# A change to a kernel

A Trainium2 kernel in raw Bass. Each change is traced through the code before it is run; then its result is given, and at the end why.

## The inputs

From the reference program:

~~~python
D_MODEL = 1024
BATCH = 1
SEQ = 256
DEPTH = 1
EPS = 1e-6
GDN_HEADS = 4
GDN_DK = 128
GDN_DV = 128
CONV_K = 4
CHUNK = 64
SWA_HEADS = 8
SWA_DH = 64
DILATED_BRANCHES = ((128, 1), (512, 4), (2048, 16))
SWA_BLOCK = 128
REL_BUCKETS = 32
REL_MAX_DIST = 2048
N_EXPERTS = 32
TOP_K = 4
D_FF = D_MODEL
SWIGLU_LIMIT = 7.0
SWIGLU_ALPHA = 1.702
MOE_BLOCK = 256
IN_WIDTHS = (GDN_HEADS * GDN_DK, GDN_HEADS * GDN_DK, GDN_HEADS * GDN_DV, GDN_HEADS * GDN_DV,
             GDN_HEADS, GDN_HEADS, SWA_HEADS * SWA_DH, SWA_HEADS * SWA_DH, SWA_HEADS * SWA_DH)
IN_DIM = sum(IN_WIDTHS)
CONV_DIM = 2 * GDN_HEADS * GDN_DK + GDN_HEADS * GDN_DV
MIX_WIDTH = GDN_HEADS * GDN_DV + SWA_HEADS * SWA_DH
kernel_name = 'hymba_gdn_dilated_swa_moe'
_drawn_inputs = setup_inputs
def setup_inputs(seed: int = 0) -> dict:
    key = jax.random.key(seed)
    ks = jax.random.split(key, 18)
    f32 = jnp.float32
    L = DEPTH
    nrm = jax.random.normal
    dt = jnp.exp(jax.random.uniform(ks[5], (L, GDN_HEADS), f32, math.log(1e-3), math.log(1e-1)))
    return {
        'x': nrm(ks[0], (BATCH, SEQ, D_MODEL), f32),
        'norm1_w': 1.0 + 0.05 * nrm(ks[1], (L, D_MODEL), f32),
        'w_in': nrm(ks[2], (L, D_MODEL, IN_DIM), f32) * D_MODEL ** -0.5,
        'conv_w': nrm(ks[3], (L, CONV_K, CONV_DIM), f32) * CONV_K ** -0.5,
        'a_log': jnp.log(jax.random.uniform(ks[4], (L, GDN_HEADS), f32, 1.0, 16.0)),
        'dt_bias': dt + jnp.log(-jnp.expm1(-dt)),
        'gdn_norm_w': 1.0 + 0.05 * nrm(ks[6], (L, GDN_DV), f32),
        'q_norm_w': 1.0 + 0.05 * nrm(ks[7], (L, SWA_DH), f32),
        'k_norm_w': 1.0 + 0.05 * nrm(ks[8], (L, SWA_DH), f32),
        'rel_bias': 0.5 * nrm(ks[9], (REL_BUCKETS, SWA_HEADS), f32),
        'w_out': nrm(ks[10], (L, MIX_WIDTH, D_MODEL), f32) * MIX_WIDTH ** -0.5,
        'norm2_w': 1.0 + 0.05 * nrm(ks[11], (L, D_MODEL), f32),
        'w_router': nrm(ks[12], (L, D_MODEL, N_EXPERTS), f32) * D_MODEL ** -0.5,
        'b_router': 0.01 * nrm(ks[13], (L, N_EXPERTS), f32),
        'w_gate_up': nrm(ks[14], (L, N_EXPERTS, D_MODEL, 2 * D_FF), f32) * D_MODEL ** -0.5,
        'b_gate_up': 0.01 * nrm(ks[15], (L, N_EXPERTS, 2 * D_FF), f32),
        'w_down': nrm(ks[16], (L, N_EXPERTS, D_FF, D_MODEL), f32) * D_FF ** -0.5,
        'b_down': 0.01 * nrm(ks[17], (L, N_EXPERTS, D_MODEL), f32),
    }
def setup_inputs(seed=0):
    import zlib
    import numpy as np
    out = dict(_drawn_inputs(seed))
    spreads = {}
    factors = {'k_norm_w': 4.171, 'b_gate_up': 8.0, 'b_down': 8.0}
    for name, (base, spread) in spreads.items():
        noise = np.random.default_rng([zlib.crc32(name.encode()), seed]).standard_normal(out[name].shape)
        drawn = base * np.exp(spread * noise) if base else spread * noise
        out[name] = __import__('jax').numpy.asarray(drawn.astype(out[name].dtype))
    for name, factor in factors.items():
        out[name] = (out[name] * factor).astype(out[name].dtype)
    return out
~~~

## The kernel

This version passes the check below. Parts that the changes do not touch are left out, as marked.

~~~python
import math
from contextlib import ExitStack
import concourse.bass as bass
import numpy as np
from concourse import mybir
ALU = mybir.AluOpType
ACT = mybir.ActivationFunctionType
AX_X = mybir.AxisListType.X
F32 = mybir.dt.float32
I32 = mybir.dt.int32
U32 = mybir.dt.uint32
P = 128
EPS = 1e-6
HG, DK = 4, 128
# ... lines 15 to 18 left out
N_EXP, TOP_K = 32, 4
LIMIT, ALPHA = 7.0, 1.702
FINE_BLOCKS = 10
LATE_BLOCKS, LAST_ORDER = 20, 24
SLOTS = 64
# ... lines 24 to 65 left out
GDN_SEQ = [(t, s) for kind, t, s in ORDER if kind == "gdn"]
# ... lines 67 to 70 left out
class Tally:
    def __init__(self, eng, sem):
        self.eng, self.sem, self.n = eng, sem, 0
    def mark(self, ins):
        ins.then_inc(self.sem, 1)
        self.n += 1
    def step(self, ins):
        self.mark(ins)
        self.eng.wait_ge(self.sem, self.n)
def hybrid_layer(nc, x, norm1_w, w_in, conv_w, a_log, dt_bias, gdn_norm_w, q_norm_w, k_norm_w,
                 rel_bias, w_out, norm2_w, w_router, b_router, w_gate_up, b_gate_up, w_down,
                 b_down, dist_table, out):
    S, D = x.shape[1], x.shape[2]
    T = S // P
    KT = D // P
# ... lines 86 to 88 left out
    MAXB = N_EXP + (S * TOP_K - N_EXP) // SLOTS + 1
# ... lines 90 to 92 left out
    with ExitStack() as ctx:
        def sb(name, shape, dt=F32):
            return ctx.enter_context(nc.sbuf_tensor(name, shape, dt))
        def sem(name):
            return ctx.enter_context(nc.semaphore(name))
        SLOT = 2048
        ZPAD, ZSWA, MATS = 12 * (S + 4), 3 * T * 512, 6 * 512
        store = sb("store", [P, 4 * SLOT + ZPAD + ZSWA + MATS + 12 * SLOT])
        REST = 4 * SLOT + ZPAD + ZSWA + MATS
# ... lines 102 to 118 stand in the diff
        ones = sb("ones", [P, P])
# ... lines 120 to 143 stand in the diff
        junk = bias[:].rearrange("p h s -> p (h s)").rearrange("p (t d) -> p t d", t=T)
# ... lines 145 to 151 stand in the diff
                    G=a1m[:, 2 * t], H=a1m[:, 2 * t + 1], I=zswa[:, t], V=zswa[:, 2 + t])
               for t in range(T)]
        cw_rows = mats[0:CONV_K * 12, 5, 0:P]
        fdist = pt[0:HS, 0, 0:TW]
# ... lines 156 to 171 stand in the diff
        GB = qk[:, 2, 256 + T * MAXB:256 + 2 * T * MAXB].rearrange("p (t b) -> p t b", t=T)
        r3 = qk[:, 3]
        tables = store[0:N_EXP, REST - 1024:REST - 512]
        top = [r3[:, 16 * t:16 * t + 8] for t in range(T)]
        lg = [r3[:, 32 + 40 * t:32 + 40 * t + N_EXP + 4] for t in range(T)]
        left = [r3[:, 112 + 40 * t:112 + 40 * t + N_EXP + 4] for t in range(T)]
        ex = [r3[:, 192 + 32 * t:224 + 32 * t] for t in range(T)]
        gone = [r3[:, 256 + 32 * t:288 + 32 * t] for t in range(T)]
        mask = [r3[:, 384 + 32 * t:416 + 32 * t] for t in range(T)]
        rm = [RM[:, t, 0:N_EXP] for t in range(T)]
        gates = [GB[:, t, 0:N_EXP] for t in range(T)]
        share = [r3[:, 320 + 32 * t:352 + 32 * t] for t in range(T)]
        gates4 = [r3[:, P * t:P * (t + 1)] for t in range(T)]
# ... lines 185 to 191 stand in the diff
        ld_x = [sem(f"ld_x{t}") for t in range(T)]
        ld_nrows, ld_w2p, ld_ba, ld_small, ld_rel = (
            sem(n) for n in ("ld_nrows", "ld_w2p", "ld_ba", "ld_small", "ld_rel"))
        ld_win = [sem(f"ld_win{i}") for i in range(4)]
        ld_wout, ld_wr, ld_moe = sem("ld_wout"), sem("ld_wr"), sem("ld_moe")
        ld_tile = [sem(f"ld_tile{i}") for i in range(6)]
# ... lines 198 to 201 left out
        dve_step, act_step, pool_step = sem("dve_step"), sem("act_step"), sem("pool_step")
# ... lines 203 to 208 left out
        gc_psum, gcrow_psum, gap_ready, e_ready = (
            sem(n) for n in ("gc_psum", "gcrow_psum", "gap_ready", "e_ready"))
        swa_sq, swa_ss, swa_root, swa_normed = sem("swa_sq"), sem("swa_ss"), sem("swa_root"), sem("swa_normed")
        qkT_psum = sem("qkT_psum")
        conv_ready, silu_ready, gsilu = sem("conv_ready"), sem("silu_ready"), sem("gsilu")
        l2_sq, l2_psum, l2_root, l2_done = sem("l2_sq"), sem("l2_psum"), sem("l2_root"), sem("l2_done")
# ... lines 215 to 222 stand in the diff
            sem(n) for n in ("cnt_psum", "nb_ready", "end_psum", "rank_psum", "rt_psum", "rt_ready", "tab_psum",
                             "tab_ready"))
        w_used = sem("w_used")
        wgu_used, wdn_used = sem("wgu_used"), sem("wdn_used")
        g_min, sig_ready, act_ready, actT_psum, actT_ready = (
            sem(n) for n in ("g_min", "sig_ready", "act_ready", "actT_psum", "actT_ready"))
# ... lines 229 to 237 stand in the diff
        PIECES = [512, 0, 1024, C_SWA, C_SWA + 512, C_SWA + 1024, C_GATE]
        CONV_AT = {1: 4, 2: 6, 3: 0, 4: 2, 5: 8, 6: 10}
        H_BANK = [0, 1, 5, 6]
        L2_SQ = [sc[:, 0], sc[:, 1], a1m[:, 2], a1m[:, 3]]
        L2_BANK = [2, 3, 0, 1]
        def slot_at(slot, odd=0):
# ... lines 244 to 248 left out
        def piece(j):
            at = slot_at(2 * (j % 4))
# ... lines 251 to 253 left out
        def wide(cols, n):
# ... lines 255 to 260 stand in the diff
                src = w_gate_up[0][e_ap, half * 4 * P:(half + 1) * 4 * P, :]
                return src.rearrange("a (p m i) n -> p m (a i n)", p=P, m=2)[:, m]
            half = tile - 4
            src = w_down[0][e_ap, half * 4 * P:(half + 1) * 4 * P, :]
            return src.rearrange("a (p c) n -> p (a c n)", p=P)
        def tile_dst(tile, odd=0):
            return store[:, bass.ds(slot_at(2 * tile, odd), 2 * SLOT)]
# ... lines 268 to 273 left out
        def _(sp):
# ... lines 275 to 319 left out
            def load_down(m, e, off):
                for hf in range(2):
                    sp.wait_ge(wdn_used, 2 * m + (2 * off + hf - 1))
                    sp.dma_start(tile_dst(4 + hf), expert_tile(bass.ds(e, 1), 4 + hf)).then_inc(ld_tile[4 + hf], 16)
            def load_early(m):
                for i in range(4):
                    sp.wait_ge(wgu_used, 4 * m + i - 3)
# ... lines 327 to 336 stand in the diff
                    if half == down_at:
                        load_down(m, e, off)
                    if whole:
                        sp.wait_ge(wgu_used, 4 * m + (4 * off + 2 * half - 2))
                        sp.wait_ge(ld_tile[2 * half], 16 * m + (16 * off + 16))
# ... lines 342 to 385 left out
        def _(pool):
# ... lines 387 to 395 left out
            c.mark(pool.affine_select(ident[:], ident[:], [[-1, P]], ALU.not_equal, 1.0, base=0,
                                      channel_multiplier=1))
            c.mark(pool.memset(zpad[:, :, 0:CONV_K - 1], 0.0))
            c.mark(pool.affine_select(ucum[:], ones[:], [[1, P]], ALU.is_ge, 0.0, base=0,
# ... lines 400 to 406 stand in the diff
            c.mark(pool.iota(col[:, 8:9], [[0, 1]], base=0, channel_multiplier=1,
                             allow_small_or_imprecise_dtypes=True))
            c.mark(pool.iota(parity[:].rearrange("p (h o) -> p h o", o=2), [[0, MAXB // 2], [1, 2]], base=0,
                             channel_multiplier=0))
# ... lines 411 to 423 left out
            for u in range(2 * T):
                pool.wait_ge(z_evac, evacuated(u + 7))
                if u < 2:
                    pool.wait_ge(l2_psum, u + 1)
# ... lines 428 to 433 stand in the diff
            act.dma_start(nrows[KT:2 * KT, :], norm2_w.rearrange("a (k p) -> (a k) p", p=P)).then_inc(ld_nrows, 16)
# ... lines 435 to 524 left out
            for u in range(4):
                act.wait_ge(l2_psum, u + 1)
                q = u >= 2
                st.mark(act.activation(a1m[:, u], bank[L2_BANK[u]][:], ACT.Ln, bias=col[:, 1:2] if q else col[:, 0:1],
                                       scale=float(DK) if q else 1.0))
            act.wait_ge(act_step, st.n)
            for u in range(4):
                lr.mark(act.activation(a1m[:, u], a1m[:, u], ACT.Exp, scale=-0.5))
            evac(6)
# ... lines 534 to 544 stand in the diff
                if t:
                    act.wait_ge(lg_psum, t)
                hl.mark(act.copy(hnT[:, 0:4], heads(bank[2 * t][:])))
            def h_sums(t):
                square_half(t, 0)
                st.step(act.activation(nrm[:, 0, 4 + t:5 + t], nrm[:, 0, 2 * t:2 * t + 1], ACT.Identity,
                                       bias=col[:, 0:1], scale=1.0 / D))
                h_left(t)
# ... lines 553 to 561 stand in the diff
            def fetch_table(func):
                st.step(act.activation(nrm[:, 0, 8:9], col[:, 2:3], func))
            for kind, a, s in ORDER:
# ... lines 565 to 597 left out
                elif kind == "T":
                    act.wait_ge(pt_psum, a + 1)
                    if a >= 2:
                        act.wait_ge(o_psum, a - 1)
# ... lines 602 to 616 stand in the diff
                act.activation(sg, gt, ACT.Sigmoid, scale=ALPHA).then_inc(sig_ready, 1)
# ... lines 618 to 645 stand in the diff
            output(two_less, bank[7])
            output(two_less + 1, bank[5])
            for t in range(T):
                act.wait_ge(acc_done, 2 * t + 2)
                act.copy(hx[:, t, 512:D], bank[2 * t + 1][:]).then_inc(out_right, 1)
# ... lines 651 to 653 left out
        def _(dve):
# ... lines 655 to 671 left out
            Tally(dve, w12_ready).step(dve.tensor_copy(w12[:], bank[4][:, 0:2 * KT]))
# ... lines 673 to 679 stand in the diff
            Tally(dve, ba_fold).mark(dve.reduce_sum(
# ... lines 681 to 776 left out
            def place(t):
# ... lines 778 to 784 stand in the diff
                st.step(dve.reduce_sum(nrm[:, 7, 2 + t:3 + t], share[t], AX_X))
# ... lines 786 to 788 left out
            for kind, a, s in ORDER:
# ... lines 790 to 838 left out
                        st.step(dve.tensor_copy(m["D"], X[:]))
# ... lines 840 to 844 left out
                        st.step(dve.tensor_copy(m["D"], Y[:]))
# ... lines 846 to 851 left out
                        gdn.mark(dve.tensor_copy(m["D"], Y[:]))
                    elif s == "K":
                        st.step(dve.tensor_tensor(heads(m["I"]), heads(Y[:]), wide(gd[:, 10, t], P), ALU.mult))
# ... lines 855 to 862 left out
                            st.mark(dve.tensor_tensor(heads(m["I"]), heads(Y[:]), wide(gd[:, 8, t], P), ALU.mult))
# ... lines 864 to 869 left out
                            gdn.mark(dve.tensor_copy(m["D"], X[:]))
                        else:
                            st.step(dve.tensor_tensor(heads(m["F"]), heads(Y[:]), wide(gd[:, 7, t], P), ALU.mult))
                            gdn.mark(dve.tensor_tensor(m["D"], X[:], m["F"], ALU.add))
# ... lines 874 to 880 left out
                        st.step(dve.tensor_tensor(heads(m["D"]), heads(m["D"]), wide(nrm[:, 6, 4 * t:4 * t + 4], P),
                                                  ALU.mult))
                        gdn.mark(dve.tensor_tensor(m["D"], m["D"], gate[:, t], ALU.mult))
# ... lines 884 to 913 left out
                else:
# ... lines 915 to 917 left out
                    else:
                        orr.mark(dve.tensor_copy(mix_swa[:, 2 * g:2 * g + 2, 0:P],
# ... lines 920 to 925 stand in the diff
            place(1)
            w2_wide = w2p[:].rearrange("p (h i) -> p i h", i=4).unsqueeze(3).to_broadcast([P, 4, 2, SLOTS])
            def turned_rows():
                return dve.tensor_tensor(xgT.rearrange("p (i h s) -> p i h s", i=4, h=2),
                                         bank[6][:].rearrange("p (i h s) -> p i h s", i=4, h=2), w2_wide, ALU.mult)
            dve.wait_ge(ld_w2p, 16)
# ... lines 932 to 946 stand in the diff
                dve.wait_ge(wgu_used, 4 * b + 4)
                dve.tensor_scalar(gt, bank[4][:], LIMIT, None, ALU.min).then_inc(g_min, 1)
                dve.tensor_scalar(up, bank[5][:], LIMIT, -LIMIT, ALU.min, ALU.max).then_inc(up_step, 1)
                dve.wait_ge(up_step, 2 * b + 1)
                dve.wait_ge(g_min, b + 1)
                dve.scalar_tensor_tensor(out=up, in0=up, scalar=1.0, in1=gt, op0=ALU.add,
                                         op1=ALU.mult).then_inc(up_step, 1)
                if not last:
                    dve.tensor_copy(oh_cur, oh4[:, bass.ds(b + 1, 1)].to_broadcast([P, SLOTS])
                                    ).then_inc(oh_ready, 1)
                dve.wait_ge(up_step, 2 * b + 2)
# ... lines 958 to 983 stand in the diff
            st.step(dve.tensor_scalar(oh, iota_b[:], beg, None, ALU.is_ge))
# ... lines 985 to 987 left out
            tr.mark(dve.tensor_scalar(nbl[0:1, MAXB:MAXB + 1], bank[4][0:1, 4:5], float(N_EXP), None, ALU.add))
# ... lines 989 to 1000 stand in the diff
                "p (t b) -> p t b", t=T)[:, :, more_b]))
# ... lines 1002 to 1007 stand in the diff
            expert_block(two_less + 1, last=True)
            for t in range(T):
                dve.wait_ge(acc_done, 2 * t + 1)
                dve.tensor_copy(hx[:, t, 0:512], bank[2 * t][:]).then_inc(out_left, 1)
        @block.tensor
        def _(pe):
# ... lines 1014 to 1160 left out
            def ranks(t):
                pe.wait_ge(mask_ready, t + 1)
                ins = mm(bank[1][:, 32 * t:32 * t + N_EXP], ustr[:], mask[t], start=t == 0, stop=True,
                         skip_group_check=True)
                if t == 0:
# ... lines 1166 to 1174 stand in the diff
                    halved = ("y", a, None) in ORDER
# ... lines 1176 to 1330 left out
            turn(3)
# ... lines 1332 to 1351 stand in the diff
                    for hf in range(2):
                        last = mm(bank[2 * t + hf][:], turned[SLOTS * hf:SLOTS * (hf + 1), t * P:(t + 1) * P],
                                  yb[SLOTS * hf:SLOTS * (hf + 1), :], start=first, stop=False,
                                  skip_group_check=True)
# ... lines 1356 to 1364 stand in the diff
                Tally(pe, gT_psum).mark(ins)
# ... lines 1366 to 1368 left out
                pe.wait_ge(nb_ready, 1)
# ... lines 1370 to 1380 stand in the diff
                    mm(bank[5][:, c], rmT[:, t], oh, start=True, stop=False)
                    mm(bank[5][:, c], ones[0:N_EXP, :], ohr, start=False, stop=True)
                    mm(bank[5][:, 128 + t * MAXB:128 + (t + 1) * MAXB], gT[t][0:N_EXP, :], oh,
# ... lines 1384 to 1390 stand in the diff
                    pe.wait_ge(ld_moe, 16 * 6)
# ... lines 1392 to 1396 left out
                for k in range(KT):
# ... lines 1398 to 1401 left out
                    if k == 0:
                        pe.wait_ge(xgT_ready, b + 1)
                    c = (k % 4) * P + (k // 4) * SLOTS
                    for dst, hf, c0 in order:
                        ins = mm(dst[SLOTS * hf:SLOTS * (hf + 1), :], xgT[:, c:c + SLOTS],
# ... lines 1407 to 1412 stand in the diff
                    ins = tp(dst[:, t * P:(t + 1) * P], SG[:, t, :], ident[:])
                ins.then_inc(SGT_psum, 1)
            def turn_act(b):
                pe.wait_ge(act_ready, b + 1)
# ... lines 1417 to 1430 stand in the diff
                last = last_at is not None
                dst, turned = (bank[5], actT_last) if last else (bank[7], actT)
                at = last_at if last else slot_at(8)
# ... lines 1434 to 1438 left out
                for f in range(4 * half, 4 * half + 4):
# ... lines 1440 to 1445 left out
                    for hf in range(2):
# ... lines 1447 to 1461 stand in the diff
                combine()
                rest(b)
            def last_two(b, odd):
                gate_up(b, odd, tiled=FINE_BLOCKS + 2)
                pe.wait_ge(y_ready, b)
# ... lines 1467 to 1475 left out
                pe.wait_ge(y_ready, b + 1)
                combine()
                down(b + 1, 1, last_at=slot_at(0, odd))
                pe.wait_ge(SGT_ready, b + 2)
# ... lines 1480 to 1489 stand in the diff
            three_less = pe.value_load(nbl[0:1, MAXB + 2:MAXB + 3], min_val=N_EXP - 3, max_val=NB_MAX - 3)
# ... lines 1491 to 1520 left out
~~~

## The check

Each version is built for the chip and then run in the instruction-level simulator with its race detector on. The run must end, and the outputs must be finite and agree with the reference within bounds. A version can fail by a data race, a semaphore race, a deadlock, NaN or inf, wrong values, a read of memory that it has not written, or a refusal by the build. The simulator fills memory that was never written with NaN and refuses most reads of bytes that still belong to an earlier tile.

## Change 1, to the kernel above

~~~diff
--- before.py
+++ after.py
@@ -102,17 +102,18 @@
         END = REST + 8 * SLOT
         SIDE = END + 2 * SLOT
         assert ZPAD + ZSWA + MATS >= 4 * SLOT + 1024
-        hx = sb("hx", [P, T, D])
-        arena1 = sb("arena1", [P, T, D])
+        flow = sb("flow", [P, T * D + 2 * SLOT + T * D + 12 * S])
+        arena1 = flow[:, 0:T * D].rearrange("p (t d) -> p t d", t=T)
+        extra = flow[:, T * D:T * D + 2 * SLOT]
+        hx = flow[:, T * D + 2 * SLOT:2 * T * D + 2 * SLOT].rearrange("p (t d) -> p t d", t=T)
         arena2 = store[:, END:END + KT * S].rearrange("p (k s) -> p k s", k=KT)
         zswa = store[:, 4 * SLOT + ZPAD:4 * SLOT + ZPAD + ZSWA].rearrange("p (u n) -> p u n", n=512)
         qkT = sb("qkT", [P, 2, HS // 2, S])
         zpad = store[:, 4 * SLOT:4 * SLOT + ZPAD].rearrange("p (c s) -> p c s", c=12)
-        conv = sb("conv", [P, 12, S])
+        conv = flow[:, 2 * T * D + 2 * SLOT:].rearrange("p (c s) -> p c s", c=12)
         bias = store[:, SIDE:SIDE + SLOT].rearrange("p (h s) -> p h s", h=HS)
         gate = store[:, SIDE + SLOT:SIDE + SLOT + D].rearrange("p (t n) -> p t n", t=T)
         sc = store[:, SIDE + SLOT + D:SIDE + 2 * SLOT].rearrange("p (g n) -> p g n", g=2)
-        extra = sb("extra", [P, 2 * SLOT])
         pt = extra[:, 0:D].rearrange("p (g n) -> p g n", g=2)
         mats = store[:, REST - MATS:REST].rearrange("p (m n) -> p m n", n=512)
         ident = sb("ident", [P, P])
@@ -120,24 +121,25 @@
         ucum = sb("ucum", [P, P])
         ustr = sb("ustr", [P, P])
         m_in, m_out, m_tri = (gate[:, 1, P * i:P * (i + 1)] for i in range(3))
-        slot2 = sb("slot2", [P, 2, SLOTS])
+        iota_p = sb("iota_p", [P, P])
         rep4 = sb("rep4", [N_EXP, P])
         iota_b = sb("iota_b", [N_EXP, MAXB])
         col = sb("col", [P, 64])
         gd = sb("gd", [P, 12, T, HG])
         wba = gate[:, 0, S:S + KT * N_EXP].rearrange("p (k n) -> p k n", k=KT)
         brt = sb("brt", [P, N_EXP])
-        own = sb("own", [N_EXP, MAXB])
         oh4 = sb("oh4", [P, MAXB])
         cw = sb("cw", [P, CONV_K, 12])
-        nrows = sb("nrows", [2 * KT, P])
+        rows_sel = sb("rows_sel", [P, P])
+        nrows = rows_sel[0:2 * KT, :]
         w12 = sb("w12", [P, 2 * KT])
         w2p = sb("w2p", [P, KT])
         nrm = sb("nrm", [P, 8, 32])
         rel = sb("rel", [REL_BUCKETS + 1, HS])
         parity = sb("parity", [1, MAXB], I32)
         nbl = sb("nbl", [1, 64], I32)
-        hn = arena1
+        win_at = sb("win_at", [1, MAXB], I32)
+        squares = arena1
         xnT = arena2
         hnT = conv[:, 0:HG].rearrange("p c s -> p (c s)").rearrange("p (k n) -> p k n", n=P)
         diag = [sc[:, t, 0:P] for t in range(T)]
@@ -145,7 +147,7 @@
         baT, fold = gate[:, 0, 0:S], nrm[:, 7, 16:16 + 2 * HG]
         mix_gdn, mix_swa = conv[:, HG:2 * HG], conv[:, 2 * HG:3 * HG]
         ug = arena1[:, 0, :].rearrange("p (t n) -> p t n", t=T)
-        a1m = arena1[:].rearrange("p t d -> p (t d)").rearrange("p (m n) -> p m n", n=512)
+        a1m = flow[:, 0:T * D].rearrange("p (m n) -> p m n", n=512)
         zpm = store[:, 4 * SLOT:4 * SLOT + 6 * 512].rearrange("p (m n) -> p m n", n=512)
         MAT = [dict(N=mats[:, 3 * t + 0], L=mats[:, 3 * t + 1], A=mats[:, 3 * t + 2],
                     D=zpm[:, 3 * t + 0], E=zpm[:, 3 * t + 1], F=zpm[:, 3 * t + 2],
@@ -156,16 +158,17 @@
         dtab = pt[0:REL_BUCKETS + 1, 1, 0:TW]
         wout = store[:, REST + 4 * SLOT:REST + 8 * SLOT].rearrange("p (k n) -> p k n", n=D)
         bgu = store[:, REST - 512:REST]
-        cv = conv[:].rearrange("p c s -> p (c s)").rearrange("p (m n) -> p m n", n=512)
-        xg, xgT, gt, up, sg, actT = (cv[:, m] for m in range(6))
+        cv = flow[:, 2 * T * D + 2 * SLOT:].rearrange("p (m n) -> p m n", n=512)
+        pad, xgT, gt, up, sg, actT = (cv[:, m] for m in range(6))
         qk = qkT[:].rearrange("p a b s -> p (a b s)").rearrange("p (m n) -> p m n", n=512)
-        actT_last, SGT_last = xg, xgT[:, 0:S]
+        actT_last, SGT_last = pad, xgT[:, 0:S]
         yb = qk[:, 0]
         wr = yb[:, 0:KT * N_EXP].rearrange("p (k e) -> p k e", e=N_EXP)
         bdn = store[:, REST - 1024:REST - 512]
-        xg_rows = xg.rearrange("q (p i) -> q i p", i=4)
         SGT = qk[:, 1, 0:S]
         SEL = qk[:, 1, S:S + T * SLOTS].rearrange("p (t s) -> p t s", t=T)
+        chosen = [qk[:, 1, S:S + P], rows_sel[:]]
+        chosen_end = [gt[:, S * t:S * (t + 1)] for t in range(T)]
         oh_cur = qk[:, 1, S + T * SLOTS:S + T * SLOTS + SLOTS]
         SG = qk[:, 2, 0:T * 2 * SLOTS].rearrange("p (t s) -> p t s", t=T)
         RM = qk[:, 2, 256:256 + T * MAXB].rearrange("p (t b) -> p t b", t=T)
@@ -185,7 +188,12 @@
         oh, ohr, since = (tables[:, 64 * i:64 * i + MAXB] for i in range(3))
         gT = [conv[:, HG + t, 0:P] for t in range(T)]
         rmT = conv[0:N_EXP, HG + T:HG + 2 * T, 0:P]
-        more, end, beg = (col[0:N_EXP, c:c + 1] for c in (24, 25, 26))
+        more, end, beg, cnt, extra_at = (col[0:N_EXP, c:c + 1] for c in (24, 25, 26, 27, 28))
+        minus_one = col[0:N_EXP, 3:4]
+        within, beyond = (tables[:, 192 + P * i:192 + P * (i + 1)] for i in range(2))
+        win_of, jump = r3[:, 448:480], r3[:, 480:512]
+        at = [left[t][:, 0:N_EXP] for t in range(T)]
+        pos4 = nrm[:, 7, 8:16]
         bank = [ctx.enter_context(nc.psum_tensor(f"bank{i}", [P, 512], F32)) for i in range(8)]
         swa_s = [bank[5], bank[6]]
         fd_dram = nc.dram_tensor("bias_by_distance", [HS, P, TW], F32, kind="Internal").ap()
@@ -215,8 +223,8 @@
         gdn_psum, gdn_dve, gdn_act = sem("gdn_psum"), sem("gdn_dve"), sem("gdn_act")
         s_psum, s_max, p_exp, p_ready, pt_psum, pt_ready, o_psum, o_ready = (
             sem(n) for n in ("s_psum", "s_max", "p_exp", "p_ready", "pt_psum", "pt_ready", "o_psum", "o_ready"))
-        h_psum, h_ready, h_sq, h_rstd, hn_ready, hT_psum, hT_left, hT_right = (
-            sem(n) for n in ("h_psum", "h_ready", "h_sq", "h_rstd", "hn_ready", "hT_psum", "hT_left", "hT_right"))
+        h_psum, h_ready, h_sq, h_rstd, hT_psum, hT_left, hT_right = (
+            sem(n) for n in ("h_psum", "h_ready", "h_sq", "h_rstd", "hT_psum", "hT_left", "hT_right"))
         lg_psum, lg_max, lg_exp, mask_ready, gates_ready, gT_psum, gT_ready = (
             sem(n) for n in ("lg_psum", "lg_max", "lg_exp", "mask_ready", "gates_ready", "gT_psum", "gT_ready"))
         cnt_psum, nb_ready, end_psum, rank_psum, rt_psum, rt_ready, tab_psum, tab_ready = (
@@ -229,9 +237,11 @@
         nbl_psum, rmT_ready, gT_made = sem("nbl_psum"), sem("rmT_ready"), sem("gT_made")
         S_ready, SG_ready, oh_ready, SGT_psum, SGT_ready = (
             sem(n) for n in ("S_ready", "SG_ready", "oh_ready", "SGT_psum", "SGT_ready"))
-        xg_psum, xg_ready, xgT_psum, xgT_ready, y_ready, acc_done, out_ready = (
-            sem(n) for n in ("xg_psum", "xg_ready", "xgT_psum", "xgT_ready", "y_ready", "acc_done",
-                             "out_ready"))
+        xgT_psum, xgT_ready, y_ready, acc_done, out_ready = (
+            sem(n) for n in ("xgT_psum", "xgT_ready", "y_ready", "acc_done", "out_ready"))
+        counts_ready, off_psum, win_ready, pad_ready, chosen_ready, ch_psum, xs_ready = (
+            sem(n) for n in ("counts_ready", "off_psum", "win_ready", "pad_ready", "chosen_ready", "ch_psum",
+                             "xs_ready"))
         up_step, out_left, out_right, st_right = (sem(n) for n in ("up_step", "out_left", "out_right", "st_right"))
         block = ctx.enter_context(nc.Block())
         win = w_in[0].rearrange("(k p) n -> p k n", p=P)
@@ -255,6 +265,9 @@
             return cols.unsqueeze(2).to_broadcast([cols.shape[0], cols.shape[1], n])
         def each_head(mask):
             return mask.unsqueeze(1).to_broadcast([P, HG, P])
+        def h_rows(t, k):
+            half, i = divmod(k, 4)
+            return hx[:, t, 512 * half:512 * (half + 1)].rearrange("q (p i) -> q i p", i=4)[:, i]
         def expert_tile(e_ap, tile):
             if tile < 4:
                 half, m = divmod(tile, 2)
@@ -327,10 +340,11 @@
                     sp.wait_ge(ld_tile[i], 16 * m + 16)
                     sp.dma_start(tile_dst(i, (m + 1) % 2), expert_tile(slice(m + 1, m + 2), i)).then_inc(ld_tile[i], 16)
                 for hf in range(2):
-                    if (m, hf) == (1, 0):
+                    if (m, hf) == (2, 0):
                         continue
-                    sp.wait_ge(wdn_used, 1 if hf == 0 else 2 * m)
-                    sp.dma_start(tile_dst(4 + hf), expert_tile(slice(m, m + 1), 4 + hf)).then_inc(ld_tile[4 + hf], 16)
+                    e = m if hf else 2
+                    sp.wait_ge(wdn_used, 2 * m if hf else 1)
+                    sp.dma_start(tile_dst(4 + hf), expert_tile(slice(e, e + 1), 4 + hf)).then_inc(ld_tile[4 + hf], 16)
             def load_block(m, e, e_next, down_at, whole, off=0, tiled=None):
                 odd = sp.value_load(parity[0:1, bass.ds(m + (off + 1), 1)], min_val=0, max_val=1)
                 for half in range(2):
@@ -400,7 +414,7 @@
                                       channel_multiplier=-1))
             c.mark(pool.affine_select(ustr[:], ones[:], [[1, P]], ALU.is_gt, 0.0, base=0,
                                       channel_multiplier=-1))
-            c.mark(pool.iota(slot2[:], [[0, 2], [1, SLOTS]], base=0, channel_multiplier=0,
+            c.mark(pool.iota(iota_p[:], [[1, P]], base=0, channel_multiplier=0,
                              allow_small_or_imprecise_dtypes=True))
             c.mark(pool.iota(iota_b[:], [[1, MAXB]], base=0, channel_multiplier=0,
                              allow_small_or_imprecise_dtypes=True))
@@ -428,6 +442,8 @@
                 else:
                     pool.wait_ge(swa_ss, u - 1)
                 sq.mark(pool.tensor_tensor(sc[:, u % 2], zswa[:, u], zswa[:, u], ALU.mult))
+            pool.wait_ge(lg_psum, T)
+            Tally(pool, pad_ready).mark(pool.memset(pad, 0.0))
         @block.scalar
         def _(act):
             act.dma_start(nrows[0:KT, :], norm1_w.rearrange("a (k p) -> (a k) p", p=P)).then_inc(ld_nrows, 16)
@@ -534,11 +550,11 @@
             silu(5)
             silu(6)
             gdn, pe_, pr = Tally(act, gdn_act), Tally(act, p_exp), Tally(act, pt_ready)
-            gs, hs, hl, hnr, le = (Tally(act, q) for q in (gsilu, h_sq, hT_left, hn_ready, lg_exp))
+            gs, hs, hl, le = (Tally(act, q) for q in (gsilu, h_sq, hT_left, lg_exp))
             def square_half(t, hf):
                 act.wait_ge(h_ready, 2 * t + hf + 1)
                 c = slice(hf * 512, (hf + 1) * 512)
-                st.step(act.activation(hn[:, t, c], hx[:, t, c], ACT.Square,
+                st.step(act.activation(squares[:, t, c], hx[:, t, c], ACT.Square,
                                        accum_out=nrm[:, 0, 2 * t + hf:2 * t + hf + 1]))
             def h_left(t):
                 act.wait_ge(hT_psum, 2 * t + 1)
@@ -553,9 +569,6 @@
                 square_half(t, 1)
                 hs.mark(act.activation(nrm[:, 1, t:t + 1], nrm[:, 0, 2 * t + 1:2 * t + 2], ACT.Sqrt,
                                        bias=nrm[:, 0, 4 + t:5 + t], scale=1.0 / D))
-            def h_normed(t):
-                act.wait_ge(h_rstd, t + 1)
-                hnr.mark(act.activation(hn[:, t, :], hx[:, t, :], ACT.Copy, scale=nrm[:, 1, 2 + t:3 + t]))
             def exps(t):
                 act.wait_ge(lg_max, t + 1)
                 le.mark(act.activation(ex[t], lg[t][:, 0:N_EXP], ACT.Exp, bias=nrm[:, 7, t:t + 1]))
@@ -602,15 +615,11 @@
                     pr.mark(act.copy(pt[:, a % 2], bank[7][:]))
                 elif kind == "R":
                     h_sums(a)
-                    h_normed(a)
                 elif kind == "G":
                     exps(a)
                     fetch_table(ACT.Sqrt)
             h_sums(1)
-            h_normed(1)
             exps(1)
-            act.wait_ge(xg_psum, 1)
-            Tally(act, xg_ready).mark(act.copy(xg, bank[6][:]))
             fetch_table(ACT.Sigmoid)
             def gated(b):
                 act.wait_ge(g_min, b + 1)
@@ -618,28 +627,42 @@
             def evacuate(b):
                 act.wait_ge(SGT_psum, b + 1)
                 act.copy(SGT, bank[7][:, 0:S]).then_inc(SGT_ready, 1)
-                act.wait_ge(xg_psum, b + 2)
-                act.copy(xg, bank[6][:]).then_inc(xg_ready, 1)
+            def window(b):
+                at8 = act.value_load(win_at[0:1, bass.ds(b, 1)], min_val=0, max_val=KT * S * TOP_K)
+                act.wait_ge(wgu_used, 4 * b)
+                act.copy(xgT.rearrange("p (i h s) -> p i h s", i=4, h=2),
+                         flow[:, bass.ds(at8, KT * SLOTS)].rearrange("p (s h i) -> p i h s", h=2, i=4)
+                         ).then_inc(xgT_ready, 1)
             def output(b, src):
                 act.wait_ge(wdn_used, 2 * b + 2)
                 act.copy(yb, src[:]).then_inc(y_ready, 1)
             def expert_block(b):
                 gated(b)
                 evacuate(b)
+                window(b + 1)
                 output(b, bank[7])
-            with act.Fori(0, FINE_BLOCKS) as b:
-                expert_block(b)
+            act.wait_ge(pad_ready, 1)
+            act.wait_ge(win_ready, 1)
+            with act.Fori(0, FINE_BLOCKS // 2) as pair:
+                for i in range(2):
+                    gated(2 * pair + i)
+                    evacuate(2 * pair + i)
+                    act.wait_ge(xs_ready, 2 * pair + (2 * i + 2))
+                    window(2 * pair + (i + 1))
+                    output(2 * pair + i, bank[7])
             act.wait_ge(gT_psum, 1)
             act.wait_ge(rt_psum, 1)
             for t in range(T):
                 Tally(act, gT_ready).mark(act.copy(gT[t], bank[5][:, t * P:(t + 1) * P]))
             Tally(act, rmT_ready).mark(act.copy(rmT, bank[5][0:N_EXP, S:2 * S].rearrange("e (t n) -> e t n", t=T)))
-            act.wait_ge(tab_ready, 6)
+            act.wait_ge(tab_ready, 7)
+            act.wait_ge(xs_ready, 16)
             two_less = act.value_load(nbl[0:1, MAXB + 1:MAXB + 2], min_val=N_EXP - 2, max_val=NB_MAX - 2)
             with act.Fori(FINE_BLOCKS, two_less) as b:
                 expert_block(b)
             gated(two_less)
             evacuate(two_less)
+            window(two_less + 1)
             gated(two_less + 1)
             act.wait_ge(SGT_psum, two_less + 2)
             act.copy(SGT_last, bank[6][:, 0:S]).then_inc(SGT_ready, 1)
@@ -673,7 +696,6 @@
             for i in range(2 * T):
                 turned_x(i)
             dve.wait_ge(consts, 20)
-            st.mark(dve.tensor_scalar(own[:], iota_b[:], col[0:N_EXP, 8:9], None, ALU.is_equal))
             st.mark(dve.tensor_copy(rep4[:].rearrange("e (c f) -> e c f", c=4),
                                     ident[0:N_EXP, 0:N_EXP].unsqueeze(1).to_broadcast([N_EXP, 4, N_EXP])))
             dd = Tally(dve, dec_dve)
@@ -778,7 +800,8 @@
                 dve.wait_ge(rank_psum, t + 1)
                 st.step(dve.scalar_tensor_tensor(out=rm[t], in0=bank[1][:, 32 * t:32 * t + N_EXP], scalar=ABSENT,
                                                  in1=gone[t], op0=ALU.add, op1=ALU.add))
-                sr.mark(dve.tensor_scalar(SEL[:, t, :], slot2[:, 0, :], rm[t][:, 0:1], None, ALU.is_equal))
+                sr.mark(dve.tensor_scalar(SEL[:, t, :], iota_p[:, 0:SLOTS], rm[t][:, 0:1], nrm[:, 1, 2 + t:3 + t],
+                                          ALU.is_equal, ALU.mult))
             def shares(t):
                 dve.wait_ge(lg_exp, t + 1)
                 st.step(dve.tensor_tensor(share[t], ex[t], mask[t], ALU.mult))
@@ -920,6 +943,7 @@
                                                  bank[7][:, 0:S].rearrange("p (q i) -> p q i", q=2)))
             st.step(dve.reduce_sum(oh4[:, 0:N_EXP], ident[:].rearrange("p (c f) -> p f c", c=4), AX_X))
             dve.tensor_copy(oh_cur, oh4[:, 0:1].to_broadcast([P, SLOTS])).then_inc(oh_ready, 1)
+            st.mark(dve.memset(minus_one, -1.0))
             h_add(1)
             h_right(1)
             router(1)
@@ -932,15 +956,50 @@
             dve.wait_ge(xgT_psum, 1)
             turned_rows().then_inc(xgT_ready, 1)
             shares(1)
-            def expert_block(b, last=False):
-                if not last:
-                    dve.wait_ge(xg_psum, b + 1)
-                    for t in range(T):
-                        ins = dve.tensor_scalar(SEL[:, t, :], slot2[:, 0, :], RM[:, t, bass.ds(b + 1, 1)], None,
-                                                ALU.is_equal)
-                    ins.then_inc(S_ready, 1)
+            dve.wait_ge(cnt_psum, 1)
+            st.step(dve.tensor_copy(cnt, bank[1][0:N_EXP, 64:65]))
+            st.step(dve.tensor_scalar(within, ones[0:N_EXP, :], cnt, float(SLOTS), ALU.mult, ALU.min))
+            Tally(dve, counts_ready).mark(dve.scalar_tensor_tensor(out=beyond, in0=ones[0:N_EXP, :], scalar=cnt,
+                                                                   in1=within, op0=ALU.mult, op1=ALU.subtract))
+            dve.wait_ge(off_psum, 1)
+            Tally(dve, win_ready).mark(dve.tensor_scalar(win_at[0:1, 0:N_EXP], bank[1][0:1, 96:96 + N_EXP], float(KT),
+                                                         None, ALU.mult))
+            st.mark(dve.tensor_scalar(extra_at, bank[1][0:N_EXP, 65:66], -float(SLOTS), None, ALU.add))
+            st.step(dve.tensor_copy(win_of, bank[1][:, 96:96 + N_EXP]))
+            st.step(dve.scalar_tensor_tensor(out=jump, in0=bank[1][:, 128:128 + N_EXP], scalar=-float(SLOTS),
+                                             in1=win_of, op0=ALU.add, op1=ALU.subtract))
+            def both(f):
+                st.mark(f(0))
+                st.step(f(1))
+            both(lambda t: dve.scalar_tensor_tensor(out=at[t], in0=rm[t], scalar=float(SLOTS), in1=jump,
+                                                    op0=ALU.is_ge, op1=ALU.mult))
+            both(lambda t: dve.tensor_tensor(at[t], at[t], rm[t], ALU.add))
+            both(lambda t: dve.scalar_tensor_tensor(out=at[t], in0=at[t], scalar=-1.0, in1=win_of, op0=ALU.mult,
+                                                    op1=ALU.subtract))
+            both(lambda t: dve.max(top[t], at[t]))
+            both(lambda t: dve.tensor_scalar(pos4[:, 4 * t:4 * t + 4], top[t][:, 0:4], -1.0, None, ALU.mult))
+            cr = Tally(dve, chosen_ready)
+            def choose(chunk, dst):
+                if chunk:
+                    st.step(dve.tensor_scalar(pos4, pos4, -float(P), None, ALU.add))
+                both(lambda t: dve.tensor_scalar(dst[t], iota_p[:], pos4[:, 4 * t:4 * t + 1], None, ALU.is_equal))
+                for k in range(1, TOP_K):
+                    both(lambda t: dve.scalar_tensor_tensor(out=dst[t], in0=iota_p[:],
+                                                            scalar=pos4[:, 4 * t + k:4 * t + k + 1], in1=dst[t],
+                                                            op0=ALU.is_equal, op1=ALU.add))
                 for t in range(T):
-                    ins = dve.tensor_scalar(SG[:, t, :], slot2[:].rearrange("p a s -> p (a s)"),
+                    cr.mark(dve.tensor_scalar(dst[t], dst[t], nrm[:, 1, 2 + t:3 + t], None, ALU.mult))
+            xs = Tally(dve, xs_ready)
+            def sorted_rows(at, n, k0, ks, src):
+                xs.mark(dve.tensor_tensor(
+                    flow[:, KT * at:KT * (at + n)].rearrange("p (s k) -> p k s", k=KT)[:, k0:k0 + ks],
+                    src[:].rearrange("p (k s) -> p k s", k=ks), wide(w2p[:, k0:k0 + ks], n), ALU.mult))
+            def expert_block(b, last=False, chunk=None):
+                if chunk is not None:
+                    choose(chunk, chosen)
+                for t in range(T):
+                    ins = dve.tensor_scalar(SG[:, t, :].rearrange("p (a s) -> p a s", a=2),
+                                            iota_p[:, 0:SLOTS].unsqueeze(1).to_broadcast([P, 2, SLOTS]),
                                             RM[:, t, bass.ds(b, 1)], GB[:, t, bass.ds(b, 1)],
                                             ALU.is_equal, ALU.mult)
                 ins.then_inc(SG_ready, 1)
@@ -958,26 +1017,28 @@
                 dve.wait_ge(sig_ready, b + 1)
                 dve.tensor_tensor(gt.rearrange("q (c r) -> q r c", c=4), up.rearrange("q (r c) -> q r c", c=4),
                                   sg.rearrange("q (r c) -> q r c", c=4), ALU.mult).then_inc(act_ready, 1)
+                if chunk is not None:
+                    dve.wait_ge(ch_psum, 2 * chunk + 1)
+                    sorted_rows(P * chunk, P, 0, 4, bank[6])
                 dve.wait_ge(actT_psum, b + 1)
                 dve.tensor_copy(actT_last if last else actT, bank[4][:]).then_inc(actT_ready, 1)
-                if not last:
-                    dve.wait_ge(xgT_psum, b + 2)
-                    turned_rows().then_inc(xgT_ready, 1)
-            dve.wait_ge(dve_step, st.n)
-            with dve.Fori(0, FINE_BLOCKS) as b:
-                expert_block(b)
+                if chunk is not None:
+                    dve.wait_ge(ch_psum, 2 * chunk + 2)
+                    sorted_rows(P * chunk, P, 4, 4, bank[6])
+            for b in range(FINE_BLOCKS):
+                expert_block(b, chunk={0: 0, 1: 1, 2: 2, 4: 3, 6: 4, 8: 5}.get(b))
             g4 = Tally(dve, gates_ready)
             for t in range(T):
                 g4.mark(dve.tensor_copy(gates4[t].rearrange("p (c e) -> p c e", c=4),
                                         gates[t].unsqueeze(1).to_broadcast([P, 4, N_EXP])))
             nb = Tally(dve, nb_ready)
-            dve.wait_ge(cnt_psum, 1)
-            cnt = bank[4][0:N_EXP, 0:1]
             st.step(dve.tensor_scalar(more, cnt, float(SLOTS), None, ALU.is_gt))
             for j in range(2, S // SLOTS):
                 ins = dve.scalar_tensor_tensor(out=more, in0=cnt, scalar=float(j * SLOTS), in1=more,
                                                op0=ALU.is_gt, op1=ALU.add)
                 (st.step if j < S // SLOTS - 1 else nb.mark)(ins)
+            for c in range(2):
+                choose(6 + c, [chosen_end[t][:, P * c:P * (c + 1)] for t in range(T)])
             dve.wait_ge(end_psum, 1)
             tr = Tally(dve, tab_ready)
             st.step(dve.tensor_scalar(col[0:N_EXP, 25:27], bank[4][0:N_EXP, 1:3], float(N_EXP), None, ALU.add))
@@ -989,12 +1050,15 @@
             rt = Tally(dve, rt_ready)
             st.step(dve.scalar_tensor_tensor(out=ohr, in0=since, scalar=-float(SLOTS), in1=oh, op0=ALU.mult,
                                              op1=ALU.mult))
-            rt.mark(dve.tensor_tensor(oh, oh, own[:], ALU.add))
+            rt.mark(dve.scalar_tensor_tensor(out=oh, in0=iota_b[:], scalar=col[0:N_EXP, 8:9], in1=oh,
+                                             op0=ALU.is_equal, op1=ALU.add))
             for less in (2, 3, 4, 5):
                 tr.mark(dve.tensor_scalar(nbl[0:1, MAXB + less - 1:MAXB + less], bank[4][0:1, 4:5], float(N_EXP - less),
                                           None, ALU.add))
             dve.wait_ge(nbl_psum, 1)
             tr.mark(dve.tensor_copy(nbl[0:1, 0:MAXB], bank[4][0:1, 128:128 + MAXB]))
+            tr.mark(dve.tensor_scalar(win_at[0:1, N_EXP:MAXB], bank[4][0:1, 192 + N_EXP:192 + MAXB], float(KT), None,
+                                      ALU.mult))
             dve.wait_ge(tab_psum, 1)
             more_b = slice(N_EXP, MAXB)
             tr.mark(dve.tensor_copy(RM[:, :, more_b], bank[5][:, 0:T * MAXB].rearrange(
@@ -1002,6 +1066,9 @@
             tr.mark(dve.tensor_copy(oh4[:, more_b], bank[5][:, 256 + N_EXP:256 + MAXB]))
             tr.step(dve.tensor_copy(GB[:, :, more_b], bank[5][:, 128:128 + T * MAXB].rearrange(
                 "p (t b) -> p t b", t=T)[:, :, more_b]))
+            dve.wait_ge(ch_psum, 14)
+            for k0, src in ((4, bank[4]), (6, bank[5]), (0, bank[6]), (2, bank[7])):
+                sorted_rows(6 * P, 2 * P, k0, 2, src)
             two_less = dve.value_load(nbl[0:1, MAXB + 1:MAXB + 2], min_val=N_EXP - 2, max_val=NB_MAX - 2)
             with dve.Fori(FINE_BLOCKS, two_less + 1) as b:
                 expert_block(b)
@@ -1166,9 +1233,10 @@
                     ins = mm(bank[1][:, 32:64], ones[:], mask[0], start=False, stop=False, skip_group_check=True)
                 rk.mark(ins)
             def gather(t):
-                for hf in range(2):
-                    ins = mm(bank[6][SLOTS * hf:SLOTS * (hf + 1), :], SEL[:, t, :],
-                             hn[:, t, hf * 512:(hf + 1) * 512], start=t == 0, stop=t == T - 1)
+                for k in range(KT):
+                    c = (k % 4) * P + (k // 4) * SLOTS
+                    ins = mm(bank[6][:, c:c + SLOTS], h_rows(t, k), SEL[:, t, :], start=(t, k) == (0, 0),
+                             stop=t == T - 1, skip_group_check=True)
                 return ins
             for kind, a, s in ORDER:
                 if kind in "yz":
@@ -1332,20 +1400,42 @@
             keep_clock()
             logits(1, 1)
             pe.wait_ge(S_ready, 1)
-            pe.wait_ge(hn_ready, 1)
             gather(0)
             keep_clock()
             ranks(1)
             keep_clock()
-            pe.wait_ge(hn_ready, T)
             pe.wait_ge(S_ready, T)
-            gather(1).then_inc(xg_psum, 1)
-            def gather_flip():
-                for c in range(4):
-                    last = tp(bank[6][:, c * P:(c + 1) * P], xg_rows[:, c], ident[:])
-                last.then_inc(xgT_psum, 1)
-            pe.wait_ge(xg_ready, 1)
-            gather_flip()
+            gather(1).then_inc(xgT_psum, 1)
+            for t in range(T):
+                ins = mm(bank[1][0:N_EXP, 64:65], mask[t], ones[:, 0:1], start=t == 0, stop=t == T - 1,
+                         skip_group_check=True)
+            Tally(pe, cnt_psum).mark(ins)
+            def offsets():
+                before = ustr[0:N_EXP, 0:N_EXP]
+                pe.wait_ge(counts_ready, 1)
+                mm(bank[1][:, 96:96 + N_EXP], within, before, start=True, stop=True, skip_group_check=True)
+                mm(bank[1][:, 128:128 + N_EXP], within, ones[0:N_EXP, 0:N_EXP], start=False, stop=False,
+                   skip_group_check=True)
+                mm(bank[1][:, 128:128 + N_EXP], beyond, before, start=False, stop=True, skip_group_check=True)
+                mm(bank[1][0:N_EXP, 65:66], before, beyond[:, 0:1], start=False, stop=False, skip_group_check=True)
+                Tally(pe, off_psum).mark(mm(bank[1][0:N_EXP, 65:66], ones[0:N_EXP, 0:N_EXP], within[:, 0:1],
+                                            start=False, stop=True, skip_group_check=True))
+            def chunk_half(c, half):
+                if half == 0:
+                    pe.wait_ge(chosen_ready, T * c + T)
+                if not (isinstance(c, int) and (c, half) == (0, 0)):
+                    pe.wait_ge(xs_ready, 2 * c + half)
+                for i in range(4):
+                    for t in range(T):
+                        ins = mm(bank[6][:, i * P:(i + 1) * P], h_rows(t, 4 * half + i), chosen[t], start=t == 0,
+                                 stop=t == T - 1)
+                ins.then_inc(ch_psum, 1)
+            def chunk_end(ks):
+                for k in ks:
+                    dst = bank[(6, 7, 4, 5)[k // 2]][:, (k % 2) * S:(k % 2 + 1) * S]
+                    for t in range(T):
+                        ins = mm(dst, h_rows(t, k), chosen_end[t], start=t == 0, stop=t == T - 1)
+                ins.then_inc(ch_psum, 1)
             def combine(first=False, final=False):
                 turned = SGT_last if final else SGT
                 for t in range(T):
@@ -1356,9 +1446,6 @@
                         if final:
                             last.then_inc(acc_done, 1)
             def late_tables():
-                for i in range(T):
-                    ins = mm(bank[4][0:N_EXP, 0:1], mask[i], ones[:, 0:1], start=i == 0, stop=i == T - 1)
-                Tally(pe, cnt_psum).mark(ins)
                 pe.wait_ge(gates_ready, T)
                 for t in range(T):
                     ins = tp(bank[5][:, t * P:(t + 1) * P], gates4[t], ident[:])
@@ -1370,11 +1457,16 @@
                 mm(bank[4][0:N_EXP, 1:2], ucum[0:N_EXP, 0:N_EXP], more, start=True, stop=True)
                 mm(bank[4][0:N_EXP, 2:3], ustr[0:N_EXP, 0:N_EXP], more, start=True, stop=True)
                 Tally(pe, end_psum).mark(mm(bank[4][0:1, 4:5], ones[0:N_EXP, 0:1], more, start=True, stop=True))
+                pe.wait_ge(chosen_ready, 8 * T)
+                pe.wait_ge(y_ready, FINE_BLOCKS)
+                chunk_end(range(4))
+                pe.wait_ge(rt_ready, 1)
+                pe.wait_ge(tab_ready, 5)
+                mm(bank[4][0:1, 128:128 + MAXB], col[0:N_EXP, 8:9], oh, start=True, stop=True)
+                mm(bank[4][0:1, 192:192 + MAXB], extra_at, oh, start=True, stop=False)
+                Tally(pe, nbl_psum).mark(mm(bank[4][0:1, 192:192 + MAXB], minus_one, ohr, start=False, stop=True))
                 for t in range(T):
                     add_mixture(t)
-                pe.wait_ge(rt_ready, 1)
-                pe.wait_ge(tab_ready, 5)
-                Tally(pe, nbl_psum).mark(mm(bank[4][0:1, 128:128 + MAXB], col[0:N_EXP, 8:9], oh, start=True, stop=True))
                 pe.wait_ge(rmT_ready, 1)
                 for t in range(T):
                     c = slice(t * MAXB, (t + 1) * MAXB)
@@ -1384,7 +1476,9 @@
                        start=True, stop=True)
                 ins = mm(bank[5][:, 256:256 + MAXB], rep4[:], oh, start=True, stop=True)
                 Tally(pe, tab_psum).mark(ins)
-                pe.wait_ge(tab_ready, 9)
+                pe.wait_ge(tab_ready, 10)
+                chunk_end(range(4, KT))
+                pe.wait_ge(xs_ready, 16)
             def gate_up(b, odd, whole=False, tiled=None):
                 first = isinstance(b, int) and b == 0
                 if first:
@@ -1407,6 +1501,8 @@
                                  store[:, slot_at(k, odd) + c0:slot_at(k, odd) + c0 + 512], start=False, stop=k == KT - 1)
                     if k % 2:
                         ins.then_inc(wgu_used, 1)
+                    if first and k == 1:
+                        offsets()
             def turn_gates(b, dst=bank[7]):
                 pe.wait_ge(SG_ready, b + 1)
                 for t in range(T):
@@ -1417,14 +1513,11 @@
                 for c in range(4):
                     ins = tp(bank[4][:, c * P:(c + 1) * P], gt[:, c * P:(c + 1) * P], ident[:])
                 ins.then_inc(actT_psum, 1)
-            def turns(b):
+            def turns(b, chunk=None):
                 turn_gates(b)
-                pe.wait_ge(S_ready, b + T + 1)
-                gather(0)
-                gather(1).then_inc(xg_psum, 1)
+                if chunk is not None:
+                    chunk_half(chunk, 0)
                 turn_act(b)
-                pe.wait_ge(xg_ready, b + 2)
-                gather_flip()
                 pe.wait_ge(actT_ready, b + 1)
                 pe.wait_ge(SGT_ready, b + 1)
             def down(b, half, last_at=None):
@@ -1447,15 +1540,17 @@
                         ins = mm(dst[SLOTS * hf:SLOTS * (hf + 1), :], turned[:, c:c + SLOTS],
                                  w[:, hf * 512:(hf + 1) * 512], start=f == 0, stop=f == KT - 1)
                 ins.then_inc(wdn_used, 1)
-            def rest(b):
-                turns(b)
+            def rest(b, chunk=None):
+                turns(b, chunk)
                 down(b, 0)
+                if chunk is not None:
+                    chunk_half(chunk, 1)
                 down(b, 1)
-            def expert_block(b, odd):
+            def expert_block(b, odd, chunk=None):
                 gate_up(b, odd)
                 pe.wait_ge(y_ready, b)
                 combine(first=isinstance(b, int))
-                rest(b)
+                rest(b, chunk)
             def later_block(b, odd, tiled=None):
                 gate_up(b, odd, whole=tiled is None, tiled=tiled)
                 pe.wait_ge(y_ready, b)
@@ -1480,10 +1575,10 @@
                 pe.wait_ge(y_ready, b + 2)
                 combine(final=True)
             gate_up(0, 0)
-            rest(0)
-            expert_block(1, 1)
+            rest(0, 0)
+            expert_block(1, 1, 1)
             with pe.Fori(1, FINE_BLOCKS // 2) as pair:
-                expert_block(2 * pair, 0)
+                expert_block(2 * pair, 0, pair + 1)
                 expert_block(2 * pair + 1, 1)
             late_tables()
             two_less = pe.value_load(nbl[0:1, MAXB + 1:MAXB + 2], min_val=N_EXP - 2, max_val=NB_MAX - 2)
~~~

### Trace

1. Hunks in order.
 - `flow` replaces `hx`, `arena1`, `conv`, `extra`. `iota_p` replaces `slot2`, `own` goes, `rows_sel` holds `nrows`, `win_at` is new, and `hn` becomes `squares`.
 - Views: `a1m`, `cv`, `pad`, `chosen`, `chosen_end`, `cnt`, `extra_at`, `within`, `beyond`, `win_of`, `jump`, `at`, `pos4`.
 - Semaphores: `hn_ready`, `xg_psum` and `xg_ready` go. `counts_ready`, `off_psum`, `win_ready`, `pad_ready`, `chosen_ready`, `ch_psum`, `xs_ready` come.
 - `h_rows` is new. In SP's early loads, down tile 4 of expert 2 is issued one m earlier.
 - Pool: `iota_p`, and a memset of `pad`.
 - ACT: `h_normed` and the copies of `xg` go; `window` comes; the fine loop runs in pairs.
 - DVE: SEL is scaled, then come counts, positions, `choose` and `sorted_rows`; the fine loop is unrolled; late tables change.
 - PE: direct `gather`, `offsets`, `chunk_half`, `chunk_end`, reordered `late_tables`, and chunks in the blocks.

2. Space. S=256, D=1024, T=2, KT=8, MAXB = 32+15+1 = 48. `flow` has 2048+4096+2048+3072 = 11264 floats, the sum of the four tensors it replaces. `slot2` and `iota_p` are both 512 bytes. `own` gives back 192 bytes and `win_at` takes 192. `nrows` and `rows_sel` are both 512 bytes per partition. Growth is zero.

3. Does the direct gather give the old layout? `c = (k % 4) * P + (k // 4) * SLOTS` puts feature 512·half + 4p + i at partition p, column 128i + 64·half + s, which is the `(i h s)` order that `turned_rows` reads. One start at (0,0) clears bank 6's bits. The other k of t=0 overwrite and t=1 adds, as the Trainium skill's PSUM page gives for matmuls without the first flag. `keep_clock` is not printed. The layout holds.

4. Removed `hn_ready` waits: is bank 6 free at `gather(0)`, and is `hx` written? `logits(1, 1)` comes earlier on PE and depends on both halves of h(1), hence on the reads of `H_BANK` 5 and 6. SEL uses `nrm[:, 1, 2 + t:3 + t]`, and `S_ready` follows it. The line that makes DVE wait for its own rstd is left out.

5. Pad. `pad` is conv[:,0:2], inside `hnT`. Pool waits for `lg_psum` ≥ 2, and logits(1) is the last reader of `hnT`. ACT waits for `pad_ready` before its windows. The largest window starts at 8192 and ends at 8704, exactly the end of `pad`.

6. Offsets in bank 1. `within` × `before` starts at column 96 over 128 partitions. Columns 128..159 and 65 then meet clear bits and accumulate. DVE's read of column 64 precedes `counts_ready`. Rank reads precede `S_ready` 2, for which PE waits before the count matmul. `win_at` becomes 8·prefix. A rank of 64 or more gives rank − 64 + total within + beyond before, which is a sorted position. The value of `ABSENT` is not printed.

7. Fine loop, block 0. DVE `choose(0)` makes `chosen_ready` 2. PE `chunk_half(0,0)` makes `ch_psum` 1, and DVE's first `sorted_rows` makes `xs_ready` 1. PE then turns act, runs `down(0,0)`, waits for `xs_ready` 1 and makes `ch_psum` 2; `xs_ready` becomes 2. ACT waited for 2·0+0+2 = 2 before `window(1)`. That window reaches at most position 128, and chunk 0 covers 128. No cycle appears.

8. Middle and last. Block 1 waits for 4, block 2 for 4, block 3 for 6, block 9 for 8+2+2 = 12. Window 4 reaches at most position 320, while six marks cover 384. PE uses chunks 2..5 at blocks 2, 4, 6 and 8, matching DVE's dictionary. `chosen[0]` covers qk columns 256..383 of row 1, below `oh_cur` at 384. Overwriting SEL is ordered by `dve.wait_ge(xgT_psum, 1)`. Reuse for a later chunk follows the earlier `ch_psum` waits.

9. Where does `chosen_end` lie? `cv` starts at flow column 8192 with rows of 512, and `gt` is row 2: conv offsets 1024..1535. So `chosen_end[0]` is 1024..1279 and `chosen_end[1]` is 1280..1535. The unchanged line `gT = [conv[:, HG + t, 0:P] for t in range(T)]` with HG=4 and conv rows of 256 gives gT[0] = 1024..1151 and gT[1] = 1280..1407. The c=0 piece of each `chosen_end[t]` is exactly `gT[t]`, on all 128 partitions.

10. Does anything separate the two in time? DVE, after block 9, marks `gates_ready`, computes `more`, marks `nb_ready`, and runs `choose(6 + c, ...)` for c = 0 and 1, waiting only on its own steps. Only then comes `dve.wait_ge(end_psum, 1)`. ACT waits for `gT_psum` 1 and `rt_psum` 1, then runs `act.copy(gT[t], bank[5]...)`. PE marks `gT_psum` straight after the gates' transposes. The `rt_psum` mark is not printed, but the printed remainder of `late_tables` has none, so it falls in unchanged lines before `pe.wait_ge(nb_ready, 1)`. Unchanged lines cannot wait on the new `chosen_ready`. So ACT's writes and DVE's writes to those bytes have no semaphore between them.

11. Might a later wait make the overlap harmless? PE reads `chosen_end` in `chunk_end(range(4))` after `chosen_ready` 16 and `y_ready` 10; neither orders ACT's copy, which comes after ACT's `y_ready` increments. PE then reads `gT[t][0:N_EXP, :]` for the GB table, and reads `chosen_end` again in `chunk_end(range(4, KT))`. Both contents would have to live in the same 128 columns at once. Whichever write is last, one reader gets the other's data: chunk 6's selection replaced by transposed gates, or gates replaced by a selection.

12. Remaining places. `rmT` is conv rows 6 and 7, in `up`, which no new view uses at that time. `sorted_rows(6 * P, 2 * P, ...)` overwrites `hx` after `ch_psum` 14; PE issued `add_mixture` before the 14th mark, and matmuls complete in program order. `xs_ready` ends at 12+4 = 16, as both waiters ask. The output copies into `hx` follow `acc_done`, behind the last window by way of `xgT_ready`.

13. Weighing. The new chunk path through the fine blocks closes. The fault is the shared home of `chosen_end` and `gT`: DVE and ACT write conv[:,4:6,0:128] unordered, and ACT's write is also unordered with PE's reads of the selection. It exists on every schedule and would also spoil values later. The race detector should meet it first, in the tables after fine block 9.

Verdict before the run: it fails with a data race (chance of passing: 4 in 100).

### Result

The version failed with a data race.

~~~text
RaceCondition: Single-core race (core 0)
WRITE(flow) without proper synchronization with prior op WRITE(flow) which is DVE instruction #440, but this WRITE is only synchronized with DVE instructions through #427.
Prior Instruction I-2291 : DVE TensorScalarPtr wait:S[dve_step]>=198 out=[dt.float32@flow_set+9216:[[11264, 128], [1, 128]]] in=[dt.float32@flow_set+9216:[[11264, 128], [1, 128]], dt.float32@nrm_set+34:[[256, 128], [1, 1]]] op0=AluOpType.mult reverse0=False op1=AluOpType.bypass reverse1=False apply_transpose=False is_tensor_scalar_addr=False is_scalar_tensor_tensor=False is_tensor_tensor_scan=False negate_second_output=False  update:S[chosen_ready]++1
Current Instruction I-1407 : ACT TensorCopy wait:S[rt_psum]>=1 out=[dt.float32@flow_set+9216:[[11264, 128], [1, 128]]] in=[dt.float32@bank5_set:[[512, 128], [1, 128]]]  update:S[gT_ready]++1
~~~

## Trying a fix

Steps 9 to 11 found this: flow+9216 is column 1024 of `conv`, shared by `gT[0]`, which ACT's I-1407 copies, and `chosen_end[0]`, which DVE's I-2291 scales. Both contents must live together, so `gT` needs another home; a wait would only spoil values. `sg` is idle then.

~~~diff
--- before.py
+++ after.py
@@ -187,5 +187,5 @@
         gates4 = [r3[:, P * t:P * (t + 1)] for t in range(T)]
         oh, ohr, since = (tables[:, 64 * i:64 * i + MAXB] for i in range(3))
-        gT = [conv[:, HG + t, 0:P] for t in range(T)]
+        gT = [conv[:, 2 * HG + t, 0:P] for t in range(T)]
         rmT = conv[0:N_EXP, HG + T:HG + 2 * T, 0:P]
         more, end, beg, cnt, extra_at = (col[0:N_EXP, c:c + 1] for c in (24, 25, 26, 27, 28))
~~~

Rows 8 and 9 of `conv` are `sg`, apart from `chosen_end` in `gt` and `rmT` in `up`. DVE's last read of `sg` precedes `gates_ready`, hence `gT_psum` and ACT's copy; the next sigmoid follows `g_min`, hence `wgu_used` and PE's table reads. Space is unchanged. The risk is a second fault in the later tables or windows that this stop hid, which the printed counts do not suggest. Chance of passing: 84 in 100.

The patched version passed the check.

The pass confirms that the tables and windows complete with `gT` in `sg`, and no second fault showed in the simulator; the patched version was not run on a chip. It cures the fault: the two contents no longer share bytes. No wait was added, and every part of the change stays, so nothing is given up. By the printed views, moving `chosen_end` to `sg` instead would also separate the bytes. That no left-out line uses `sg` during the tables rests on the pass.

## Why change 1 failed

The message reports two writes to the same bytes with no order between them. The code shows why an added wait would not be enough: two views that are live together need separate bytes, since an order between the writes cannot keep both contents. Before the change, nothing in the printed lines but `gT` used these columns at that time. DVE's block work on `gt` came before `gates_ready`, and its next write waits for `wgu_used` of a later block.

A chip would be harmed (not run). The engines run independently and synchronize only through semaphores, as the Trainium skill's architecture page says.

The trace in hindsight. The verdict before the run was right. Step 9 decided it by computing that the c=0 piece of `chosen_end[t]` equals `gT[t]`; step 10 supplied the missing order. Both hold, as do step 2's space growth of zero and the final counts in step 12, `ch_psum` 14 and `xs_ready` 16. Step 10 inferred where the unprinted `rt_psum` mark falls; the message is consistent with that. Step 12 relied on the unprinted body of `add_mixture`, step 4 on an unprinted rstd wait; the patched version's pass supports both in the simulator only. Step 11's reader conflict agrees with the code but was not run separately.

To carry over. When a change gives a new buffer an alias in reused storage, compute its column range and compare it with every other view of that storage live at the same time, including unchanged views declared through another name and row width.
